# Half-row buffer sharing, early output gating in the delta-rule heads, and one-step-ahead operand splitting in the seven-product matmuls

A Trainium2 kernel in Tile, reviewed for correctness before it was run.

## The reference

~~~python
import jax, jax.numpy as jnp
from jax import lax
import numpy as np
D_MODEL = 1024
BATCH = 1
SEQ = 1024
DEPTH = 1
N_META = 16
CHUNK = 64
META_PAD = (-N_META) % CHUNK
DN_HEADS = 8
DN_DK = 128
DN_DV = 128
DN_QK = DN_HEADS * DN_DK
DN_VW = DN_HEADS * DN_DV
DN_CONV = 5
SC_WIDTH = 1024
SC_CONV = 3
D_FF = -(-8 * D_MODEL // (3 * 256)) * 256
RMS_EPS = 1e-6
L2_EPS = 1e-6
SPLIT_SIZES = [DN_QK, DN_QK, DN_VW, DN_VW, 2 * DN_HEADS, 2 * DN_HEADS,
               SC_WIDTH, SC_WIDTH, SC_WIDTH, D_MODEL, D_MODEL]
W_IN_COLS = sum(SPLIT_SIZES)
SPLIT_POINTS = list(np.cumsum(SPLIT_SIZES)[:-1].tolist())
kernel_name = "hybrid_deltanet_shortconv_encoder"
def rmsnorm(x, w):
    xf = x.astype(jnp.float32)
    y = xf * lax.rsqrt(jnp.mean(xf * xf, axis=-1, keepdims=True) + RMS_EPS)
    return (y * w.astype(jnp.float32)).astype(x.dtype)
def l2norm(t):
    return t * lax.rsqrt(jnp.sum(t * t, axis=-1, keepdims=True) + L2_EPS)
def depthwise_conv_centred(x, w):
    K, C = w.shape
    r = K // 2
    return lax.conv_general_dilated(
        x, w[:, None, :].astype(x.dtype), window_strides=(1,), padding=[(r, r)],
        dimension_numbers=("NWC", "WIO", "NWC"), feature_group_count=C)
def chunk_gated_delta_rule(q, k, v, g, beta):
    Bsz, T, H, dk = q.shape
    dv = v.shape[-1]
    N = T // CHUNK
    def chunks(t):
        return t.reshape(Bsz, N, CHUNK, H, t.shape[-1]).transpose(0, 1, 3, 2, 4)
    q, k, v = chunks(q), chunks(k), chunks(v)
    g = g.reshape(Bsz, N, CHUNK, H).transpose(0, 1, 3, 2)
    beta = beta.reshape(Bsz, N, CHUNK, H).transpose(0, 1, 3, 2)
    g = jnp.cumsum(g, axis=-1)
    tri = jnp.tril(jnp.ones((CHUNK, CHUNK), dtype=bool))
    strict = jnp.tril(jnp.ones((CHUNK, CHUNK), dtype=bool), -1)
    decay = jnp.exp(jnp.where(tri, g[..., :, None] - g[..., None, :], -jnp.inf))
    kk = jnp.einsum("bnhid,bnhjd->bnhij", k, k)
    lmat = jnp.where(strict, beta[..., :, None] * kk * decay, 0.0)
    a = lmat + jnp.eye(CHUNK, dtype=lmat.dtype)
    rhs = jnp.concatenate([v * beta[..., None], k * (beta * jnp.exp(g))[..., None]], axis=-1)
    sol = lax.linalg.triangular_solve(a, rhs, left_side=True, lower=True, unit_diagonal=True)
    u, w = sol[..., :dv], sol[..., dv:]
    qk = jnp.einsum("bnhid,bnhjd->bnhij", q, k) * decay
    q_dec = q * jnp.exp(g)[..., None]
    g_last = g[..., -1]
    k_dec = k * jnp.exp(g_last[..., None] - g)[..., None]
    xs = tuple(jnp.moveaxis(t, 1, 0) for t in (qk, q_dec, k_dec, u, w, jnp.exp(g_last)))
    def step(S, inp):
        qk_c, qd_c, kd_c, u_c, w_c, gl_c = inp
        v_new = u_c - jnp.einsum("bhcd,bhde->bhce", w_c, S)
        o_c = (jnp.einsum("bhcd,bhde->bhce", qd_c, S)
               + jnp.einsum("bhij,bhje->bhie", qk_c, v_new))
        S = S * gl_c[..., None, None] + jnp.einsum("bhcd,bhce->bhde", kd_c, v_new)
        return S, o_c
    S0 = jnp.zeros((Bsz, H, dk, dv), jnp.float32)
    _, o = lax.scan(step, S0, xs)
    return o.transpose(1, 0, 3, 2, 4).reshape(Bsz, T, H, dv)
def gated_deltanet_bidir(q, k, v, z, b_raw, a_raw, conv_w, A_log, dt_bias, norm_w):
    Bsz, L, _ = q.shape
    f32 = jnp.float32
    qkv = jax.nn.silu(depthwise_conv_centred(jnp.concatenate([q, k, v], axis=-1), conv_w)).astype(f32)
    qc, kc, vc = jnp.split(qkv, [DN_QK, 2 * DN_QK], axis=-1)
    qc = l2norm(qc.reshape(Bsz, L, DN_HEADS, DN_DK)) * (DN_DK ** -0.5)
    kc = l2norm(kc.reshape(Bsz, L, DN_HEADS, DN_DK))
    vc = vc.reshape(Bsz, L, DN_HEADS, DN_DV)
    beta = jax.nn.sigmoid(b_raw.astype(f32)).reshape(Bsz, L, 2, DN_HEADS)
    g = -jnp.exp(A_log.astype(f32)) * jax.nn.softplus(
        a_raw.astype(f32).reshape(Bsz, L, 2, DN_HEADS) + dt_bias.astype(f32))
    def pad(t):
        return jnp.pad(t, [(0, 0), (META_PAD, 0)] + [(0, 0)] * (t.ndim - 2))
    qp, kp, vp, bp, gp = pad(qc), pad(kc), pad(vc), pad(beta), pad(g)
    o_fwd = chunk_gated_delta_rule(qp, kp, vp, gp[:, :, 0], bp[:, :, 0])
    def flip(t):
        return jnp.flip(t, axis=1)
    o_bwd = flip(chunk_gated_delta_rule(flip(qp), flip(kp), flip(vp), flip(gp[:, :, 1]), flip(bp[:, :, 1])))
    o = (o_fwd + o_bwd)[:, META_PAD:]
    o = o * lax.rsqrt(jnp.mean(o * o, axis=-1, keepdims=True) + RMS_EPS) * norm_w.astype(f32)
    o = o * jax.nn.silu(z.reshape(Bsz, L, DN_HEADS, DN_DV).astype(f32))
    return o.reshape(Bsz, L, DN_VW).astype(z.dtype)
def setup_inputs(seed: int = 0) -> dict:
    key = jax.random.key(seed)
    ks = jax.random.split(key, 20)
    f32 = jnp.float32
    def nrm(k, shape, scale):
        return jax.random.normal(k, shape, f32) * scale
    x = jax.random.normal(ks[0], (BATCH, SEQ, D_MODEL), f32)
    meta_tokens = nrm(ks[1], (N_META, D_MODEL), 1.0)
    norm1_w = 1.0 + nrm(ks[2], (DEPTH, D_MODEL), 0.02)
    w_in = nrm(ks[3], (DEPTH, D_MODEL, W_IN_COLS), D_MODEL ** -0.5)
    dn_conv_w = nrm(ks[4], (DEPTH, DN_CONV, DN_QK * 2 + DN_VW), DN_CONV ** -0.5)
    A_log = jnp.log(jax.random.uniform(ks[5], (DEPTH, 2, DN_HEADS), f32, 1.0, 16.0))
    dt = jnp.exp(jax.random.uniform(ks[6], (DEPTH, 2, DN_HEADS), f32, np.log(1e-3), np.log(1e-1)))
    dt_bias = dt + jnp.log(-jnp.expm1(-dt))
    dn_norm_w = 1.0 + nrm(ks[7], (DEPTH, DN_DV), 0.02)
    sc_conv_w = nrm(ks[8], (DEPTH, SC_CONV, SC_WIDTH), SC_CONV ** -0.5)
    w_branch_dn = nrm(ks[9], (DEPTH, DN_VW, D_MODEL), DN_VW ** -0.5)
    w_branch_sc = nrm(ks[10], (DEPTH, SC_WIDTH, D_MODEL), SC_WIDTH ** -0.5)
    w_out = nrm(ks[11], (DEPTH, D_MODEL, D_MODEL), D_MODEL ** -0.5)
    norm2_w = 1.0 + nrm(ks[12], (DEPTH, D_MODEL), 0.02)
    w_gate_up = nrm(ks[13], (DEPTH, D_MODEL, 2 * D_FF), D_MODEL ** -0.5)
    w_down = nrm(ks[14], (DEPTH, D_FF, D_MODEL), D_FF ** -0.5)
    final_norm_w = 1.0 + nrm(ks[15], (D_MODEL,), 0.02)
    return {"x": x, "meta_tokens": meta_tokens, "norm1_w": norm1_w, "w_in": w_in,
            "dn_conv_w": dn_conv_w, "A_log": A_log, "dt_bias": dt_bias, "dn_norm_w": dn_norm_w,
            "sc_conv_w": sc_conv_w, "w_branch_dn": w_branch_dn, "w_branch_sc": w_branch_sc,
            "w_out": w_out, "norm2_w": norm2_w, "w_gate_up": w_gate_up, "w_down": w_down,
            "final_norm_w": final_norm_w}
def reference(x, meta_tokens, norm1_w, w_in, dn_conv_w, A_log, dt_bias, dn_norm_w,
              sc_conv_w, w_branch_dn, w_branch_sc, w_out, norm2_w, w_gate_up, w_down,
              final_norm_w):
    Bsz = x.shape[0]
    meta = jnp.broadcast_to(meta_tokens[None].astype(x.dtype), (Bsz, N_META, x.shape[-1]))
    h_res = jnp.concatenate([meta, x], axis=1)
    for l in range(DEPTH):
        h = rmsnorm(h_res, norm1_w[l])
        proj = h @ w_in[l]
        (q, k, v, z, b_raw, a_raw, sc_b, sc_c, sc_x, gate_a, gate_b) = jnp.split(proj, SPLIT_POINTS, axis=-1)
        o_dn = gated_deltanet_bidir(q, k, v, z, b_raw, a_raw, dn_conv_w[l], A_log[l], dt_bias[l], dn_norm_w[l])
        y_a = o_dn @ w_branch_dn[l]
        y_b = (sc_b * depthwise_conv_centred(sc_c * sc_x, sc_conv_w[l])) @ w_branch_sc[l]
        merged = jax.nn.sigmoid(gate_a) * y_a + jax.nn.sigmoid(gate_b) * y_b
        h_res = h_res + merged @ w_out[l]
        h2 = rmsnorm(h_res, norm2_w[l])
        gu = h2 @ w_gate_up[l]
        h_res = h_res + (jax.nn.silu(gu[..., :D_FF]) * gu[..., D_FF:]) @ w_down[l]
    out = rmsnorm(h_res, final_norm_w)
    return out[:, N_META:]
_drawn_inputs = setup_inputs
def setup_inputs(seed=0):
    import zlib
    import numpy as np
    out = dict(_drawn_inputs(seed))
    spreads = {}
    factors = {'meta_tokens': 3.73,
     'norm1_w': 2.724,
     'dn_norm_w': 29.639,
     'norm2_w': 13.373,
     'final_norm_w': 8.189}
    for name, (base, spread) in spreads.items():
        noise = np.random.default_rng([zlib.crc32(name.encode()), seed]).standard_normal(out[name].shape)
        drawn = base * np.exp(spread * noise) if base else spread * noise
        out[name] = __import__('jax').numpy.asarray(drawn.astype(out[name].dtype))
    for name, factor in factors.items():
        out[name] = (out[name] * factor).astype(out[name].dtype)
    return out
~~~

## The kernel before

This version passed the check below.

Parts that the change does not touch are left out, as marked.

~~~python
from contextlib import ExitStack
import concourse.bass as bass
import concourse.tile as tile
from concourse import mybir
from concourse.masks import make_identity
from concourse._compat import with_exitstack
F32 = mybir.dt.float32
F32R = mybir.dt.float32r
I32 = mybir.dt.int32
AF = mybir.ActivationFunctionType
ALU = mybir.AluOpType
PSUM = bass.MemoryType.PSUM
DRAM = bass.MemoryType.DRAM
P = 128
D = 1024
KT = 8
SEQ = 1024
META = 16
L = SEQ + META
C0 = 48
LP = C0 + L
H = 8
NC = 8
FF = 2816
NF = FF // P
EPS = 1e-6
NEG = -1e30
OQ, OK, OV, OZ, OBA, OSB, OSC, OSX, OGA, OGB = (
    0, 1024, 2048, 3072, 4096, 4128, 5152, 6176, 7200, 8224)
class Clock:
# ... lines 31 to 35 left out
    def region(self, ap):
# ... lines 37 to 52 left out
        return key, p, p + a[0][1], lo, lo + 1 + sum(s * (n - 1) for s, n in a[1:])
    def known(self, ap, write=False, e=None):
        key, p0, p1, lo, hi = self.region(ap)
        t = self.free.get(key, 0.0) if write else 0.0
# ... lines 57 to 163 left out
class Engine:
    def __init__(self, engine, name, clock):
        self.engine, self.name, self.clock = engine, name, clock
    def __getattr__(self, op):
# ... lines 168 to 173 left out
class Engines:
    def __init__(self, nc, clock):
        for field, name in (("tensor", "pe"), ("vector", "dve"), ("scalar", "act"), ("gpsimd", "pool"), ("sync", "sp")):
            setattr(self, field, Engine(getattr(nc, field), name, clock))
@with_exitstack
def encoder_layer(ctx: ExitStack, tc: tile.TileContext, x, meta, norm1_w, w_in,
# ... lines 180 to 186 left out
    keep = ctx.enter_context(tc.tile_pool(name="keep", bufs=1))
    keep.tile([P, 24], F32, name="pad")
    wp = ctx.enter_context(tc.tile_pool(name="wp", bufs=2))
    ap_ = ctx.enter_context(tc.tile_pool(name="ap", bufs=1))
    ps = ctx.enter_context(tc.tile_pool(name="ps", bufs=3, space=PSUM))
    dr = ctx.enter_context(tc.tile_pool(name="dr", bufs=1, space=DRAM))
# ... lines 193 to 196 left out
    def s4(n=1024):
        return tp.tile([P, 1024], F32, tag="s4", name=uid("s4"), bufs=4)[:, :n]
    def psm():
        return ps.tile([P, 512], F32, tag="m", name=uid("pm"), bufs=3)
    def psd():
        return ps.tile([P, 512], F32, tag="e", name=uid("pe"), bufs=2)
    def pss():
        return ps.tile([P, 512], F32, tag="d", name=uid("pd"), bufs=2)
    def psv():
        lock["bank"] = ps.tile([P, 512], F32, tag="v", name=uid("pv"), bufs=1)
# ... lines 207 to 211 left out
    ident = keep.tile([P, P], F32, name="ident")
    make_identity(tc.nc, ident)
    mm = nc.tensor.matmul
    def transpose(dst, src, n=P):
        nc.tensor.transpose(dst, src, ident[:n, :n])
    def split(hi, lo, src):
# ... lines 218 to 220 left out
    def rawtile(shape):
        raw_slots.append(raw_slots.pop(0))
        pool, tag = raw_slots[-1]
        return pool.tile(shape, F32, tag=tag, name=uid("raw"), bufs=1)
    def wtiles(shape):
        return [wp.tile(shape, F32R, tag=g, name=uid(g), bufs=2) for g in ("wh", "wl")]
# ... lines 227 to 246 left out
    minus_half = keep.tile([P, 9], F32, name="minus_half")
# ... lines 248 to 253 left out
    RD = D ** -0.5
    def rms_scale(pool, src, p, tag, junk):
        ss = pool.tile([P, 2], F32, tag=tag, name=uid(tag), bufs=3)
# ... lines 257 to 261 left out
    def norm_T(t, rs, hn):
        if t == KT - 1:
            diag = tp.tile([P, P], F32, tag="diag", name=uid("diag"), bufs=1)
# ... lines 265 to 292 left out
    p_d = [dr.tile([P, SEQ], F32, name=f"p_d{i}") for i in range(KT)]
    yc_d = [dr.tile([P, SEQ], F32, name=f"yc_d{i}") for i in range(KT)]
    ta_d = [dr.tile([P, SEQ], F32, name=f"ta_d{i}") for i in range(KT)]
    tb_d = [dr.tile([P, SEQ], F32, name=f"tb_d{i}") for i in range(KT)]
    z_d = [dr.tile([P, SEQ], F32, name=f"z_d{i}") for i in range(H)]
    o_d = [dr.tile([P, SEQ], F32, name=f"o_d{i}") for i in range(KT)]
    xn_d = [dr.tile([P, D], F32, name=f"xn_d{i}") for i in range(KT)]
    cols = keep.tile([P, 25], F32, name="cols")
    def low(shape, dtype=F32R):
        return [ap_.tile([P, n, *shape], dtype, tag=f"al{i}", name=uid("al")) for i, n in enumerate((4, 2, 2))]
# ... lines 303 to 305 left out
    high_tiles = [ap_.tile([P, 4, LP], F32R, tag=f"ah{i}", name=f"hTh{i}") for i in range(2)]
    hx = eighths(high_tiles), eighths(low_tiles)
    ph1 = ctx.enter_context(ExitStack())
    c1 = ph1.enter_context(tc.tile_pool(name="c1", bufs=1))
    d1 = ph1.enter_context(tc.tile_pool(name="d1", bufs=1))
    HALF = ((0, 520), (520, 520))
    QCH = ((0, 336), (336, 320), (656, 384))
    QUERY = ((14, 322), *QCH[1:])
    HOP, DEP = 150, 127
    T = clock.T
# ... lines 316 to 321 left out
    def A():
        return on("act")
    def after(*aps):
        return max(clock.known(x) for x in aps) + 495
    class Job:
# ... lines 327 to 337 left out
    spent = {"conv": 0.0, "short": 0.0, "fs": 0.0, "norm": 0.0}
    def enqueue(lane, gen):
        j = Job(gen)
        if not lanes[lane]:
            spent[lane] = max(spent[lane], min(spent.values()))
        lanes[lane].append(j)
        return j
    def force(job):
        lock["forced"] = True
        for q in lanes.values():
# ... lines 348 to 353 left out
    WEIGHT = {"conv": 1.0, "short": 1.0, "fs": 4.0, "norm": 0.1}
    rest = []
    t_h = {n: dr.tile([P, 4, 512], F32, name=f"sum_{n}") for n in ("T1", "T2", "T3", "T4")}
    def block_sums():
        a, b = (d1.tile([P, 2, L], F32, tag="kq", name=uid("tt"), bufs=3).rearrange("p a t -> p (a t)")[:, :2048]
# ... lines 359 to 381 left out
    def pump():
        while T["dve"] <= T["pe"] + 700:
# ... lines 384 to 396 left out
            if len(cand) > 1 and "short" in cand:
                cand.remove("short")
            k = min(cand, key=lambda q: spent[q])
            T["dve"] = max(now, lanes[k][0].ready)
            spent[k] += lanes[k][0].step() * WEIGHT[k]
            if lanes[k][0].done:
# ... lines 403 to 421 left out
    def run_late(flush=False):
        while late and (flush or late[0][0] <= T["pe"]):
            late.pop(0)[1]()
    raws = []
    def row_buffer():
        if len(raws) >= 3:
            force(raws[-3])
        return d1.tile([P, 1044], F32, tag="ra", name=uid("ra"), bufs=3)
    def half_buffer():
        return d1.tile([P, 512], F32, tag="rb", name=uid("rb"), bufs=1)
    def conv_buffer():
        return d1.tile([P, 512], F32, tag="yb", name=uid("yb"), bufs=1)
    def conv_job(raw, dst, col, st_, first):
        for h0, hn in ((first, 520 - first), HALF[1]):
            acc = dst[:, h0:h0 + hn]
            while st_["rows"] < h0 + hn + 4:
                yield max(T["pe"], T["dve"]) + 300
            yield after(raw[:, h0:h0 + hn + 4], acc)
            for t in (0, 1, 3, 4):
                nc.vector.scalar_tensor_tensor(out=acc, in0=raw[:, h0 + t:h0 + t + hn], scalar=wc[:, t, col:col + 1],
                                               in1=acc, op0=ALU.mult, op1=ALU.add)
                V()
                yield T["dve"] + DEP
            while lock["exp"] and not lock["forced"]:
                yield max(T["pe"], T["dve"]) + 200
            nc.scalar.activation(acc, acc, AF.Silu)
            t = A()
        yield t
    def u_qkv(h, i, w):
        st_ = heads[h]
        col = (8 + h, h, 16 + h)[i]
        raw = None
        sub = {"rows": 0}
        for ci, (t0, n) in enumerate(QUERY if i == 1 else QCH):
            po = psm()
            yield from dense_steps(po, w, hx, t0, n, sweep=(h == i == ci == 0))
            if raw is None:
                if i == 0:
                    while freed < h - 2:
                        T["pe"] += 100
                        yield
                    st_["kq"] = d1.tile([P, 2, L], F32, tag="kq", name=uid("kq"), bufs=3)
                    st_["vT"] = d1.tile([P, L], F32, tag="vT", name=uid("vT"), bufs=2)
                dst = (st_["kq"][:, 0], st_["kq"][:, 1], st_["vT"])[i]
                raw = row_buffer()
                if i != 1:
                    nc.gpsimd.memset(raw[:, 0:2], 0.0)
                nc.gpsimd.memset(raw[:, L + 2:L + 4], 0.0)
            def evict(raw=raw, dst=dst, po=po, t0=t0, n=n, ci=ci):
                nc.scalar.copy(raw[:, 2 + t0:2 + t0 + n], po[:, :n])
                nc.scalar.activation(dst[:, t0:t0 + n], po[:, :n], AF.Copy, scale=wc[:, 2, col:col + 1])
                sub["rows"] = 2 + t0 + n if ci < 2 else L + 4
            later(pe(), evict)
            if ci == 1:
                job = enqueue("conv", conv_job(raw, dst, col, sub, META if i == 1 else 0))
                raws.append(job)
        key = ("tk", "tq", "tv")[i]
        def watch():
            return job.done
        st_[key] = watch
    def short_job(cx, j, ycs):
        for i in range(2):
            yc = conv_buffer()
            ycs.append(yc)
            nc.scalar.activation(yc[:, :512], cx[:, 1 + 512 * i:513 + 512 * i], AF.Copy, scale=cols[:, j:j + 1])
            yield A()
            for t in range(1, 3):
                nc.vector.scalar_tensor_tensor(out=yc[:, :512], in0=cx[:, 1 + t + 512 * i:1 + t + 512 * i + 512],
                                               scalar=cols[:, 8 * t + j:8 * t + j + 1], in1=yc[:, :512],
                                               op0=ALU.mult, op1=ALU.add)
                V()
                yield T["dve"] + DEP
            nc.sync.dma_start(yc_d[j][:, 512 * i:512 * i + 512], yc[:, :512])
    def u_short(j, i, w):
        st_ = shorts[j]
        if i < 2:
            for t0, n in ((14, 322), (336, 320), (656, 384)):
                po = psm()
                yield from dense_steps(po, w, hx, t0, n)
                if "cx" not in st_:
                    st_["cx"] = row_buffer()
                    nc.gpsimd.memset(st_["cx"][:, 1026:1028], 0.0)
                    raws.append(Job(iter(())))
                sl = st_["cx"][:, t0 - 14:t0 - 14 + n]
                def evict(sl=sl, po=po, n=n):
                    if i == 0:
                        nc.scalar.copy(sl, po[:, :n])
                    else:
                        nc.vector.tensor_tensor(out=sl, in0=po[:, :n], in1=sl, op=ALU.mult)
                later(pe(), evict)
            if i == 1:
                run_late(True)
                st_["yc"] = []
                st_["job"] = enqueue("short", short_job(st_["cx"], j, st_["yc"]))
                raws[st_["ri"]] = st_["job"]
            else:
                st_["ri"] = len(raws) - 1
        else:
            force(shorts[-1]["job"])
            run_late(True)
            ycs = [half_buffer(), conv_buffer()]
            for i2 in range(2):
                nc.sync.dma_start(ycs[i2], yc_d[j][:, 512 * i2:512 * i2 + 512])
            for i2 in range(2):
                po = psm()
                yield from dense_steps(po, w, hx, META + 512 * i2, 512)
                def evict(yc=ycs[i2], po=po, i2=i2):
                    nc.vector.tensor_tensor(out=yc, in0=po, in1=yc, op=ALU.mult)
                    nc.sync.dma_start(p_d[j][:, 512 * i2:512 * i2 + 512], yc)
                later(pe(), evict)
    def u_z(h, w):
        for i in range(2):
            po = psm()
            yield from dense_steps(po, w, hx, META + 512 * i, 512)
            def evict(po=po, i=i):
                th = half_buffer()[:, :512]
                nc.scalar.activation(th, po, AF.Silu)
                nc.sync.dma_start(z_d[h][:, 512 * i:512 * i + 512], th)
            later(pe(), evict)
    def cs(c):
        return slice(META + c * P, META + (c + 1) * P)
    B = lambda b: slice(32 * b, 32 * b + 32)
    def fs_job(h, fN, fP):
        for j in range(31):
            n = 31 - j
            r = j // 2 + 1
            tm = dn.tile([P, 136], F32, tag="tm", name=uid("tm"), bufs=1)
# ... lines 549 to 564 left out
    def take(who):
        while lock["scan"] is not None:
            yield T["pe"] + 100
        lock["scan"] = who
        if lock["bank"] is not None:
            yield clock.known(lock["bank"], True, "pe") + 45
    def g_decay(h, st_):
        st_["exp"] = {}
        PQ = st_["PQ"] = PQs[h % 2]
# ... lines 574 to 598 left out
    def g_norm(h, st_):
        kq = st_["kq"]
        kT, qT = kq[:, 0], kq[:, 1]
        small = dn.tile([P, 9, 11], F32, tag="small", name=uid("small"), bufs=3)
# ... lines 603 to 606 left out
        kn = dn.tile([P, 9, P], F32, tag="kn", name=uid("kn"), bufs=3)
        st_["kn"] = kn
        def square(src, dst, p=P):
            jk = dn.tile([P, P], F32, tag="jk", name=uid("jk"))
            nc.scalar.activation(jk[:p], src, AF.Square, accum_out=dst)
            return A()
        def tok(c2):
            pt = psd().rearrange("p (c a d) -> p c a d", c=2, a=2)
            for c in range(2):
# ... lines 616 to 628 left out
        Nm = dn.tile([META, META], F32, tag="Nm", name=uid("Nm"), bufs=2)
# ... lines 630 to 663 left out
        NP = st_["NP"] = NPs[h % 2]
        PQ = st_["PQ"]
# ... lines 666 to 689 left out
    def g_meta(h, st_):
        Nm = st_["Nm"]
        ndm = dr.tile([META, META], F32, tag="ndm", name=uid("ndm"), bufs=2)
        mN = dn.tile([P, META, META], F32, tag="mN", name=uid("mN"))[:META]
# ... lines 694 to 701 left out
        for j in range(META - 1):
            tm = dn.tile([META, META], F32, tag="tmm", name=uid("tm"))[:, j + 1:]
# ... lines 704 to 706 left out
    def g_inv(h, st_):
        NP = st_["NP"]
        yield from take("inv")
        E = psv().rearrange("p (d c i) -> p d c i", d=2, c=NC)
        fN = dn.tile([P, 2, 512], F32, tag="fN", name=uid("fN")).rearrange("p a (j i) -> p (a j) i", i=32)
        fP = dn.tile([P, 16, 32], F32, tag="fP", name=uid("fP"))
# ... lines 713 to 732 left out
        XT = dn.tile([P, 2, 512], F32, tag="fN", name=uid("XT"))
        Z = XT[:, 0].rearrange("p (d c i) -> p d c i", d=2, c=NC)
# ... lines 735 to 739 left out
        W = dn.tile([P, 16, 32], F32, tag="fP", name=uid("W")).rearrange("p (d c) i -> p d c i", d=2)
# ... lines 741 to 744 left out
        T2 = dn.tile([P, NC, 32], F32, tag="T2", name=uid("T2"))
# ... lines 746 to 815 left out
    def g_scan(h, st_):
# ... lines 817 to 825 left out
        O = st_["O"] = dn.tile([P, NC, P], F32, tag="o", name=uid("o"), bufs=2)
# ... lines 827 to 830 left out
        w = dn.tile([P, P], F32, tag="w0", name=uid("w"))
# ... lines 832 to 835 left out
        S0 = dn.tile([P, P], F32, tag="S0", name=uid("S"), bufs=2)
        nc.vector.tensor_copy(S0, bank[:, 1])
        yield V()
        S = [S0, None]
        seen = set()
        for i in range(NC):
# ... lines 842 to 851 left out
            for d in act_:
                c = cd[d]
                r0[d] = dn.tile([P, P], F32, tag=f"r{d}", name=uid("r0"))
# ... lines 855 to 867 left out
            for d in range(2):
                c = cd[d]
                w[d] = dn.tile([P, P], F32, tag=f"w{d}", name=uid("w"))
                nc.scalar.activation(w[d], b1[:, 2 + d], AF.Copy, scale=ce[:, c, d:d + 1])
            for d in range(2):
                c = cd[d]
                v2[d] = dn.tile([P, P], F32, tag=f"v2{d}", name=uid("v2"))
# ... lines 875 to 884 left out
            if i < NC - 1:
                yield t
                for d in range(2):
                    Sn = dn.tile([P, P], F32, tag=f"S{d}", name=uid("S"), bufs=2)
# ... lines 889 to 899 left out
            for d in range(2):
# ... lines 901 to 908 left out
                if first:
                    nc.scalar.activation(oacc[c], b2[:, d], AF.Copy, scale=eg)
                    A()
                else:
# ... lines 913 to 915 left out
            for c, d, first in adds:
                nc.vector.tensor_tensor(out=oacc[c], in0=b2[:, 2 + d], in1=oacc[c], op=ALU.add)
                if not first:
                    jk = dn.tile([P, P], F32, tag="jk", name=uid("jk"))
                    nc.scalar.activation(jk, oacc[c], AF.Square, accum_out=sso[:, c:c + 1])
            yield t
    def g_out(h, st_):
# ... lines 923 to 933 left out
        yield A()
        job = enqueue("norm", norm())
        while not job.done:
            yield T["pe"] + 300
        yield after(y)
        for c4 in range(2):
            oT = O[:, 4 * c4:4 * c4 + 4]
            for c in range(4):
                nc.scalar.activation(oacc[4 * c4 + c], oacc[4 * c4 + c], AF.Copy, scale=y[:, 4 * c4 + c:4 * c4 + c + 1])
                t = A()
            scaled_heads += c4
            yield t
            yield from take("out")
            pt = vbank()
            for c in range(4):
                transpose(pt[:, c], oacc[4 * c4 + c])
            yield pe()
            nc.scalar.activation(oT, pt, AF.Copy, scale=cols[:, 24:25])
            t = A()
            lock["scan"] = None
            nc.sync.dma_start(o_d[h][:, c4 * 512:(c4 + 1) * 512].rearrange("p (c t) -> p c t", c=4), oT)
            yield t
    heads = [dict() for _ in range(H)]
    shorts = [dict() for _ in range(8)]
    qkv_units = [(off + h * P, lambda w, h=h, i=i: u_qkv(h, i, w), h, i)
                 for h in range(H) for i, off in enumerate((OK, OQ, OV))]
# ... lines 960 to 964 left out
    NEAR = 1
# ... lines 966 to 981 left out
    def split_part(u, i, must=True):
        k = slice(4 * (i // 2), 4 * (i // 2) + 4)
        if not must and clock.known(u[1][0][:, k] if i % 2 else u[2]) > max(T["pe"], T[("act", "dve")[i % 2]]):
            return
        u[3][0] = i + 1
# ... lines 987 to 1044 left out
    with tc.tile_pool(name="st", bufs=1) as st:
        w1row = st.tile([P, D], F32, name="w1row")
        warm = st.tile([P, 1], F32, name="warm")
        nc.gpsimd.memset(warm, 0.0)
        nc.scalar.activation(warm, warm, AF.Square)
        baT = d1.tile([P, L], F32, tag="vT", name="baT", bufs=2)[:64]
        wba = st.tile([P, KT, 64], F32R, name="wba")
        raw_ba = st.tile([P, KT, 32], F32, name="wba_raw")
        rows = st.tile([P, 2, P], F32, name="rows")
        wc = c1.tile([P, 5, 24], F32, name="wc")
        xs = [st.tile([P, D], F32, name=f"xr{t}") for t in range(9)]
        jk = st.tile([P, D], F32, name="jk_first")
        rss = [st.tile([P, 2], F32, name=f"rs{t}") for t in range(9)]
# ... lines 1058 to 1216 left out
    beta, negG2, negEG, ed, eGl, eG = (c1.tile([P, 9, 16], F32, name=n) for n in ("beta", "negG2", "negEG", "ed", "eGl", "eG"))
    Dm = c1.tile([META, 8, META], F32, name="Dm")
    grow = dr.tile([8, 9, 2, P], F32, name="grow")
    def g_gates():
        small_v = V
        scratch = vS.rearrange("p a b -> p (a b)")
        BA = scratch[:, 0:288].rearrange("p (c n) -> p c n", c=9)
        a_, e_, z_, z2, sr = (scratch[:, 288 + 144 * i:432 + 144 * i].rearrange("p (c n) -> p c n", c=9) for i in range(5))
        dtb, alg = (c1.tile([P, 16], F32, name=n) for n in ("dtb", "alg"))
# ... lines 1226 to 1310 left out
    dn = ph1.enter_context(tc.tile_pool(name="dn", bufs=1))
    vS = dn.tile([P, 9, P], F32, name="vS")
    NPs, PQs = ([dn.tile([P, NC, 2, P], F32, name=f"{n}{i}") for i in range(2)] for n in ("NP", "PQ"))
    tris = NPs[0].rearrange("p c d i -> p (c d) i")
    mask2 = c1.tile([P, 2, P], F32, name="mask2")
# ... lines 1316 to 1331 left out
    meta_inv = [dn.tile([P, P], F32, name=f"meta_inv{i}") for i in range(2)]
    for m_ in meta_inv:
        nc.gpsimd.memset(m_, 0.0)
    SPL = 4
# ... lines 1336 to 1367 left out
    tp = ctx.enter_context(tc.tile_pool(name="tp", bufs=1))
    def big(tag, shape, dtype=F32R):
        return tp.tile(shape, dtype, tag=tag, name=uid(tag))
    mg = [None, None]
    lo, hi = slice(0, 512), slice(512, 1024)
    halves = (lo, hi)
    add = lambda out, a, b: nc.vector.tensor_tensor(out=out, in0=a, in1=b, op=ALU.add)
    slots = {"b0": tp, "b1": tp, "b2": tp, "b3": tp, "mB": tp, "mA": tp, "al0": ap_, "ah0": ap_, "ah1": ap_}
    def pair(tag):
        return slots[tag].tile([P, 4, D], F32, tag=tag, name=uid("pair"))
    def block(dst, w, r, c):
        nc.sync.dma_start(dst, w[512 * c:512 * c + 512, halves[r]].rearrange("(k p) n -> p k n", p=P))
    def by_two(f, out, a, b):
        for k in (slice(0, 2), slice(2, 4)):
            f(out[:, k], a[:, k], b[:, k])
    ring = [(tp, ("raw0", "raw1")), (wp, ("wh", "wl")), (wp, ("raw0", "raw1")), (wp, ("wh", "wl"))]
    steps_done = 0
    def halved(pr, k, n):
# ... lines 1386 to 1388 left out
        h_, l_ = (pool.tile([P, D], F32R, tag=g, name=uid(g), bufs=2 if g[0] == "w" else 1) for g in tags)
        split(h_[:, :n], l_[:, :n], pr[:, k, :n])
        return h_, l_
    def snap(n):
        keep_ = ap_.tile([P, 4, 512], F32, tag=("al1", None, "al2", "al1")[n], name=uid("snap"))
        return [keep_[:, t] for t in range(4)]
    def seven(pairs, X, Y, tok, evict, between, moving={}, snap=snap, last_first=False):
        p1s = u2s = p5s = None
        ready = []
        for n, (key, bank, first) in enumerate((("A", X, True), ("B", Y, True), ("C", X, False), ("D", Y, True),
                                                ("E", X, False), ("F", Y, False), ("G", X, False))):
            for f in between[n][0]:
                f()
            for k in range(4):
                h_, l_ = ready.pop(0) if ready else halved(pairs[key], k, 512 if key in moving else D)
                bh, bl = moving[key](k) if key in moving else (h_[:, hi], l_[:, hi])
                for t in range(4):
                    c = slice(t * P, t * P + P)
                    for j, (a, b) in enumerate(((h_, bh), (h_, bl), (l_, bh))):
                        fresh = first and k == j == 0
                        mm(bank[t], a[:, c], b, start=fresh, stop=first and k == 3 and j == 2,
                           skip_group_check=not first)
                for f in between[n][1 + k]:
                    f()
            if n in (0, 2, 3):
                keep_ = snap(n)
                for t in range(4):
                    nc.scalar.copy(keep_[t], bank[t])
# ... lines 1417 to 1422 left out
            elif n == 6:
                evict(1, tok[0], bank, None)
            else:
                if last_first and n == 5:
                    ready = [halved(pairs["G"], k, D) for k in range(4)]
                evict(*((0, tok[0], bank, p1s), (1, tok[1], bank, p5s), (0, tok[1], bank, u2s))[(1, 4, 5).index(n)])
    def p_block(dst, kh, half):
        for k in range(4):
            nc.sync.dma_start(dst[:, k], p_d[4 * kh + k][:, halves[half]])
    L_ = lambda d, key: d[key][:, :, lo]
    R_ = lambda d, key: d[key][:, :, hi]
    w_gate = {"a": w_in[:, OGA:OGA + D], "b": w_in[:, OGB:OGB + D]}
    gb = {k: pair(t) for k, t in zip("ABCDEG", ("b0", "b1", "b2", "b3", "mB", "mA"))}
    gb["F"] = gb["B"]
    ga, sc, dn_ = {}, {}, {}
    def t_block(d, key, n):
        nc.sync.dma_start(R_(d, key), t_h[n])
    def g_block(d, key, r, c):
        block(L_(d, key), w_gate["b" if d is gb else "a"], r, c)
    def new(d, key, tag):
        d[key] = pair(tag)
    front = [
        lambda: (g_block(gb, "A", 0, 0), g_block(gb, "E", 1, 0)),
        lambda: (g_block(gb, "C", 1, 1), g_block(gb, "B", 0, 1), t_block(gb, "C", "T2")),
        lambda: (by_two(sub, L_(gb, "E"), L_(gb, "A"), L_(gb, "E")), t_block(gb, "D", "T1"), t_block(gb, "E", "T3")),
        lambda: (by_two(sub, L_(gb, "C"), L_(gb, "C"), L_(gb, "E")), by_two(add, L_(gb, "D"), L_(gb, "C"), L_(gb, "A")),
                 g_block(gb, "G", 1, 1), t_block(gb, "G", "T4"))]
    front.pop(0)()
    yc = s4(SEQ)
    nc.sync.dma_start(yc, yc_d[7])
    for i in range(2):
        po = psany()
        dense(po, cover[1], hx, C0 + META + 512 * i, 512)
        nc.vector.tensor_tensor(out=yc[:, halves[i]], in0=po, in1=yc[:, halves[i]], op=ALU.mult)
        front.pop(0)()
    nc.sync.dma_start(p_d[7], yc)
    for f in front:
        f()
    raw_slots.extend((tp, f"raw{i}") for i in range(2))
    bank_m = [psm(), psm(), psm(), psd()]
    bank_d = [psd(), pss(), pss(), psv()]
    def states(r, half):
        c = slice(C0 + META + 512 * half, C0 + META + 512 * half + 512)
        return lambda k: tuple(x[4 * r + k][:, c] for x in hx)
    def pieces(n=4):
        return [t[:, halves[i]] for t in (s4() for _ in range(n // 2)) for i in range(2)]
    def evict_gate(dst):
        def evict(r, half, bank, plus):
            for t in range(4):
                if plus is None:
                    if t % 2 == 0:
                        two = pieces(2)
                    x_ = two[t % 2]
                    nc.scalar.activation(x_, bank[t], AF.Tanh, scale=0.5)
                else:
                    x_ = plus[t]
                    add(x_, bank[t], x_)
                    nc.scalar.activation(x_, x_, AF.Tanh, scale=0.5)
                nc.sync.dma_start(dst[4 * r + t][:, halves[half]], x_)
        return evict
    def times_z(j):
        o_ = big("w2", [P, D], F32)
        nc.sync.dma_start(o_, o_d[j])
        for h_ in halves:
            z_ = tp.tile([P, 512], F32, tag="t2", name=uid("t2"), bufs=2)
            nc.sync.dma_start(z_, z_d[j][:, h_])
            nc.vector.tensor_tensor(out=o_[:, h_], in0=o_[:, h_], in1=z_, op=ALU.mult)
        nc.sync.dma_start(o_d[j], o_)
    during_gb = [
        [[], [], [], [], []],
        [[lambda: (new(ga, "A", "b0"), g_block(ga, "A", 0, 0))], [], [], [], []],
        [[], [lambda: by_two(sub, L_(gb, "F"), L_(gb, "B"), L_(gb, "C"))], [], [], []],
        [[lambda: (new(ga, "E", "b2"), g_block(ga, "E", 1, 0), t_block(ga, "E", "T3"))], [], [], [], []],
        [[lambda: (new(ga, "C", "b3"), g_block(ga, "C", 1, 1), t_block(ga, "C", "T2"))], [],
         [lambda: by_two(sub, L_(ga, "E"), L_(ga, "A"), L_(ga, "E"))], [], []],
        [[lambda: (new(ga, "D", "mB"), t_block(ga, "D", "T1"))], [], [],
         [lambda: by_two(sub, L_(ga, "C"), L_(ga, "C"), L_(ga, "E"))], []],
        [[lambda: (new(ga, "B", "b1"), g_block(ga, "B", 0, 1), ga.update(F=ga["B"]))], [],
         [lambda: by_two(add, L_(ga, "D"), L_(ga, "C"), L_(ga, "A"))], [], []]]
    during_ga = [
        [[lambda: (new(ga, "G", "mA"), g_block(ga, "G", 1, 1), t_block(ga, "G", "T4"))], [], [], [], []],
        [[lambda: (new(sc, "A", "b0"), block(L_(sc, "A"), w_bsc, 0, 0), p_block(R_(sc, "A"), 0, 0))], [], [], [], []],
        [[], [lambda: by_two(sub, L_(ga, "F"), L_(ga, "B"), L_(ga, "C"))], [], [], []],
        [[lambda: (new(sc, "E", "b2"), block(L_(sc, "E"), w_bsc, 1, 0), p_block(R_(sc, "E"), 0, 1))], [], [], [], []],
        [[lambda: (new(sc, "C", "b3"), block(L_(sc, "C"), w_bsc, 1, 1), p_block(R_(sc, "C"), 1, 1))], [],
         [lambda: by_two(sub, L_(sc, "E"), L_(sc, "A"), L_(sc, "E"))], [], []],
        [[lambda: new(sc, "D", "mB")], [lambda: by_two(sub, R_(sc, "D"), R_(sc, "E"), R_(sc, "A"))],
         [lambda: by_two(sub, R_(sc, "E"), R_(sc, "C"), R_(sc, "E"))],
         [lambda: by_two(sub, L_(sc, "C"), L_(sc, "C"), L_(sc, "E"))], []],
        [[lambda: (new(sc, "B", "b1"), block(L_(sc, "B"), w_bsc, 0, 1), p_block(R_(sc, "B"), 1, 0))],
         [lambda: by_two(add, R_(sc, "C"), R_(sc, "E"), R_(sc, "A"))],
         [lambda: by_two(add, L_(sc, "D"), L_(sc, "C"), L_(sc, "A"))], [], []]]
    for j in range(H):
        during_gb[1 + j // 2][2 + 2 * (j % 2)].append(lambda j=j: times_z(j))
    for d, X, Y, dst, during in ((gb, bank_m, bank_d, tb_d, during_gb), (ga, bank_d, bank_m, ta_d, during_ga)):
        seven(d, X, Y, (0, 1), evict_gate(dst), during, {"A": states(0, 0), "B": states(1, 0), "F": states(1, 1)},
              lambda n: pieces())
    def sc_late():
        PF, PG = sc["F"], sc["G"] = pair("ah0"), pair("ah1")
        p_block(PF[:, :, hi], 1, 1)
        block(PG[:, :, lo], w_bsc, 1, 1)
    def gate_half(src, j, half, ths):
        if j % 2 == 0:
            ths.append(s4())
        th = ths[-1][:, halves[j % 2]]
        nc.sync.dma_start(th, src[j][:, halves[half]])
        return th
    def evict_sc(r, half, bank, plus):
        ths = []
        for t in range(4):
            th = gate_half(tb_d, 4 * r + t, half, ths)
            if mg[r] is None:
                mg[r] = big(("mA", "mB")[r], [P, 4, SEQ], F32)
            x_ = bank[t]
            if plus is not None:
                x_ = plus[t]
                add(x_, bank[t], x_)
            nc.vector.scalar_tensor_tensor(out=mg[r][:, t, halves[half]], in0=th, scalar=1.0, in1=x_,
                                           op0=ALU.add, op1=ALU.mult)
    def evict_dn(r, half, bank, plus):
        ths = []
        for t in range(4):
            th = gate_half(ta_d, 4 * r + t, half, ths)
            x_ = bank[t]
            if plus is not None:
                x_ = plus[t]
                add(x_, bank[t], x_)
            nc.vector.scalar_tensor_tensor(out=th, in0=th, scalar=1.0, in1=x_, op0=ALU.add, op1=ALU.mult)
            m_ = mg[r][:, t, halves[half]]
            add(m_, m_, th)
    def o_block(key, kh, half):
        for k in range(4):
            nc.sync.dma_start(dn_[key][:, k, hi], o_d[4 * kh + k][:, halves[half]])
    w_part = lambda key, r, c: block(dn_[key][:, :, lo], w_bdn, r, c)
    none = [[], [], [], [], []]
    during_sc = [
        [[sc_late], [], [], [], []],
        [[lambda: (new(dn_, "A", "b0"), w_part("A", 0, 0), o_block("A", 0, 1))],
         [lambda: by_two(sub, L_(sc, "F"), L_(sc, "B"), L_(sc, "C"))], [],
         [lambda: by_two(sub, R_(sc, "G"), R_(sc, "B"), R_(sc, "C"))], []],
        [[lambda: (new(dn_, "F", "al0"), o_block("F", 1, 0))],
         [lambda: (new(dn_, "E", "b1"), w_part("E", 1, 0), o_block("E", 0, 0))], [], [], []],
        [[lambda: (new(dn_, "C", "b3"), w_part("C", 1, 1))], [lambda: by_two(sub, L_(dn_, "E"), L_(dn_, "A"), L_(dn_, "E"))], [],
         [lambda: by_two(sub, R_(dn_, "E"), R_(dn_, "F"), R_(dn_, "E"))], []],
        [[], [lambda: by_two(add, R_(dn_, "C"), R_(dn_, "E"), R_(dn_, "A"))], [],
         [lambda: by_two(sub, L_(dn_, "C"), L_(dn_, "C"), L_(dn_, "E"))], []],
        [[lambda: (new(dn_, "B", "b2"), w_part("B", 0, 1), o_block("B", 1, 1))], [], [], [], []],
        [[lambda: new(dn_, "D", "ah0")], [], [], [], []]]
    seven(sc, bank_m, bank_d, (0, 1), evict_sc, during_sc)
    wo = {}
    def wo_tiles(g, tags):
        wo[g] = [big(t, [P, 4, D]) for t in tags]
    def wo_row(j):
        raw = s4(D)
# ... lines 1577 to 1585 left out
    during_dn = [
        [[lambda: (new(dn_, "G", "ah1"), w_part("G", 1, 1))], [lambda: by_two(add, L_(dn_, "D"), L_(dn_, "C"), L_(dn_, "A"))], [],
         [lambda: by_two(sub, R_(dn_, "D"), R_(dn_, "F"), R_(dn_, "C"))], []],
        [[], [lambda: by_two(sub, L_(dn_, "F"), L_(dn_, "B"), L_(dn_, "C"))], [],
         [lambda: by_two(sub, R_(dn_, "G"), R_(dn_, "B"), R_(dn_, "C"))], []],
        none,
        [[lambda: wo_tiles(0, ("b0", "b3"))], [lambda: wo_row(0)], [lambda: wo_row(1)], [lambda: wo_row(2)], []],
        [[], [lambda: wo_row(3)], [lambda: wo_tiles(1, ("b2", "b1"))], [lambda: wo_row(4)], []],
        none,
        [[out_tile, lambda: wo_row(5)], [], [lambda: wo_row(6)], [lambda: wo_row(7)], []]]
    seven(dn_, bank_d, bank_m, (1, 0), evict_dn, during_dn, last_first=True)
    woh, wol = ([wo[j // 4][i][:, j % 4] for j in range(KT)] for i in range(2))
    rot["i"] = 7
    wrow = big("w2", [P, D], F32)
    nc.sync.dma_start(wrow, norm2_w[0:1, :].broadcast_to([P, D]))
    b_hl = [ap_.tile([P, 2, 4, 512], F32R, tag=f"ah{i}", name=f"b_hl{i}") for i in range(2)]
# ... lines 1602 to 1630 left out
    act_d = [dr.tile([P, SEQ], F32, name=f"act_d{j}") for j in range(NF)]
    HK = NF // 2
    t_d = [dr.tile([P, 2, D], F32, name=f"t_d{k}") for k in range(HK)]
    s_d = [dr.tile([P, 4, 512], F32, name=f"s_d{k}") for k in range(HK)]
# ... lines 1635 to 1678 left out
    def down_sums(k, behind=None):
        r = ap_.tile([P, 2, D], F32, tag="al2", name=uid("sums"))
# ... lines 1681 to 1695 left out
    NR = 5
# ... lines 1697 to 1702 left out
    def operands(a, b, k):
# ... lines 1704 to 1710 left out
        else:
            if rings is None:
                rings = eighths([ap_.tile([P, 4, D], F32R, tag=f"ah{i}", name=f"ring_h{i}") for i in range(2)]), eighths(low([D]))
# ... lines 1714 to 1739 left out
    p1_2 = [tp.tile([P, 512], F32, tag="t2", name=uid("t2"), bufs=2) for _ in range(2)]
# ... lines 1741 to 1748 left out
    for j in range(NF):
        if j == 1:
            s_hl[1] = ap_.tile([P, 2, 2, KT, P], F32R, tag="al0", name="s_hl1")
            u_hl[1] = ap_.tile([P, 2, 4, P], F32R, tag="al1", name="u_hl1")
# ... lines 1753 to 1762 left out
        if j >= HK:
            k = j - HK
            a11, a21 = (tp.tile([P, 512], F32, tag="t2", name=uid("t2"), bufs=2) for _ in range(2))
# ... lines 1766 to 1811 left out
    def finish(t, put_off=False):
        ss = keep.tile([P, 4], F32, tag="ss3", name=uid("ss3"), bufs=2)
# ... lines 1814 to 1840 left out
    def finish_last(kept, put_off):
        r, o_ = rows[7], out[7 * P:8 * P]
        ss = keep.tile([P, 4], F32, tag="ss3", name=uid("ss3"), bufs=2)
# ... lines 1844 to 1856 left out
    for n, (a, b, bank) in enumerate((("A11", "B11", bank_x), ("A12", "B21", bank_y), ("S2", "T2", bank_x), ("S1", "T1", bank_y),
# ... lines 1858 to 1869 left out
        for t in range(4):
# ... lines 1871 to 1884 left out
            if n == 4:
                sq = half_ss[4 + t] = keep.tile([P, 1], F32, name=f"sq{t}")
# ... lines 1887 to 1893 left out
_INS = ["x", "meta_tokens", "norm1_w", "w_in", "dn_conv_w", "A_log", "dt_bias", "dn_norm_w", "sc_conv_w",
        "w_branch_dn", "w_branch_sc", "w_out", "norm2_w", "w_gate_up", "w_down", "final_norm_w"]
def kernel(**inputs):
# ... lines 1897 to 1902 left out
    for name in _INS:
        a = _np.ascontiguousarray(inputs[name])
        arrays[f"in_{name}_dram"] = a
        args.append(nc.dram_tensor(f"in_{name}_dram", a.shape, mybir.dt.from_np(a.dtype), kind="ExternalInput").ap())
    args.append(nc.dram_tensor("out_0_dram", (1, SEQ, D), F32, kind="ExternalOutput").ap())
# ... lines 1908 to 1912 left out
~~~

## The change

The change multiplies each head's normalised output by silu(z) while it is evacuated from PSUM in `g_out`, so the later `times_z` pass with its extra DRAM round trip goes away. The two 2 KiB scratch buffers become one pool of two halves, `rb0` and `rb1`, with a held set, shared by the short convolution, the z projection and the output stage. In `seven`, the hi/lo split of the next operand is issued right after the current group of matmuls, across product boundaries and, through `then`, across successive calls. This lets the vector engine prepare operands before the tensor engine needs them.

~~~diff
--- before.py
+++ after.py
@@ -426,12 +426,22 @@
     def row_buffer():
         if len(raws) >= 3:
             force(raws[-3])
         return d1.tile([P, 1044], F32, tag="ra", name=uid("ra"), bufs=3)
-    def half_buffer():
-        return d1.tile([P, 512], F32, tag="rb", name=uid("rb"), bufs=1)
-    def conv_buffer():
-        return d1.tile([P, 512], F32, tag="yb", name=uid("yb"), bufs=1)
+    held_halves = set()
+    next_half = [0]
+    def free_halves():
+        return [i for i in (next_half[0], 1 - next_half[0]) if i not in held_halves]
+    def half_buffer(hold=False):
+        if not free_halves():
+            force(shorts[-1]["job"])
+        i = free_halves()[0]
+        next_half[0] = 1 - i
+        t = d1.tile([P, 512], F32, tag=f"rb{i}", name=uid("rb"), bufs=1)
+        if hold:
+            held_halves.add(i)
+            return t, i
+        return t
     def conv_job(raw, dst, col, st_, first):
         for h0, hn in ((first, 520 - first), HALF[1]):
             acc = dst[:, h0:h0 + hn]
             while st_["rows"] < h0 + hn + 4:
@@ -478,12 +488,14 @@
         key = ("tk", "tq", "tv")[i]
         def watch():
             return job.done
         st_[key] = watch
-    def short_job(cx, j, ycs):
+    def short_job(cx, j):
         for i in range(2):
-            yc = conv_buffer()
-            ycs.append(yc)
+            while not free_halves():
+                yield T["pe"] + 200
+            yc, held = half_buffer(True)
+            yield max(clock.known(yc, True), after(cx))
             nc.scalar.activation(yc[:, :512], cx[:, 1 + 512 * i:513 + 512 * i], AF.Copy, scale=cols[:, j:j + 1])
             yield A()
             for t in range(1, 3):
                 nc.vector.scalar_tensor_tensor(out=yc[:, :512], in0=cx[:, 1 + t + 512 * i:1 + t + 512 * i + 512],
@@ -491,8 +503,9 @@
                                                op0=ALU.mult, op1=ALU.add)
                 V()
                 yield T["dve"] + DEP
             nc.sync.dma_start(yc_d[j][:, 512 * i:512 * i + 512], yc[:, :512])
+            held_halves.discard(held)
     def u_short(j, i, w):
         st_ = shorts[j]
         if i < 2:
             for t0, n in ((14, 322), (336, 320), (656, 384)):
@@ -510,25 +523,27 @@
                         nc.vector.tensor_tensor(out=sl, in0=po[:, :n], in1=sl, op=ALU.mult)
                 later(pe(), evict)
             if i == 1:
                 run_late(True)
-                st_["yc"] = []
-                st_["job"] = enqueue("short", short_job(st_["cx"], j, st_["yc"]))
+                st_["job"] = enqueue("short", short_job(st_["cx"], j))
                 raws[st_["ri"]] = st_["job"]
             else:
                 st_["ri"] = len(raws) - 1
         else:
             force(shorts[-1]["job"])
             run_late(True)
-            ycs = [half_buffer(), conv_buffer()]
             for i2 in range(2):
-                nc.sync.dma_start(ycs[i2], yc_d[j][:, 512 * i2:512 * i2 + 512])
-            for i2 in range(2):
+                while not free_halves():
+                    T["pe"] += 100
+                    yield
+                yc, held = half_buffer(True)
+                nc.sync.dma_start(yc, yc_d[j][:, 512 * i2:512 * i2 + 512])
                 po = psm()
                 yield from dense_steps(po, w, hx, META + 512 * i2, 512)
-                def evict(yc=ycs[i2], po=po, i2=i2):
+                def evict(yc=yc, held=held, po=po, i2=i2):
                     nc.vector.tensor_tensor(out=yc, in0=po, in1=yc, op=ALU.mult)
                     nc.sync.dma_start(p_d[j][:, 512 * i2:512 * i2 + 512], yc)
+                    held_halves.discard(held)
                 later(pe(), evict)
     def u_z(h, w):
         for i in range(2):
             po = psm()
@@ -536,8 +551,9 @@
             def evict(po=po, i=i):
                 th = half_buffer()[:, :512]
                 nc.scalar.activation(th, po, AF.Silu)
                 nc.sync.dma_start(z_d[h][:, 512 * i:512 * i + 512], th)
+                heads[h]["z"] = i
             later(pe(), evict)
     def cs(c):
         return slice(META + c * P, META + (c + 1) * P)
     B = lambda b: slice(32 * b, 32 * b + 32)
@@ -935,10 +951,17 @@
         job = enqueue("norm", norm())
         while not job.done:
             yield T["pe"] + 300
         yield after(y)
+        while not heads[h].get("z"):
+            yield T["pe"] + 300
         for c4 in range(2):
             oT = O[:, 4 * c4:4 * c4 + 4]
+            while not free_halves():
+                yield T["pe"] + 200
+            z_, held = half_buffer(True)
+            yield clock.known(z_, True)
+            nc.sync.dma_start(z_, z_d[h][:, c4 * 512:(c4 + 1) * 512])
             for c in range(4):
                 nc.scalar.activation(oacc[4 * c4 + c], oacc[4 * c4 + c], AF.Copy, scale=y[:, 4 * c4 + c:4 * c4 + c + 1])
                 t = A()
             scaled_heads += c4
@@ -946,11 +969,13 @@
             yield from take("out")
             pt = vbank()
             for c in range(4):
                 transpose(pt[:, c], oacc[4 * c4 + c])
-            yield pe()
-            nc.scalar.activation(oT, pt, AF.Copy, scale=cols[:, 24:25])
-            t = A()
+            yield max(pe(), after(z_))
+            nc.vector.scalar_tensor_tensor(out=oT, in0=pt, scalar=cols[:, 24:25], in1=z_.rearrange("p (c t) -> p c t", c=4),
+                                           op0=ALU.mult, op1=ALU.mult)
+            t = V()
+            held_halves.discard(held)
             lock["scan"] = None
             nc.sync.dma_start(o_d[h][:, c4 * 512:(c4 + 1) * 512].rearrange("p (c t) -> p c t", c=4), oT)
             yield t
     heads = [dict() for _ in range(H)]
@@ -1391,11 +1416,21 @@
         return h_, l_
     def snap(n):
         keep_ = ap_.tile([P, 4, 512], F32, tag=("al1", None, "al2", "al1")[n], name=uid("snap"))
         return [keep_[:, t] for t in range(4)]
-    def seven(pairs, X, Y, tok, evict, between, moving={}, snap=snap, last_first=False):
+    ready = []
+    def seven(pairs, X, Y, tok, evict, between, moving={}, snap=snap, last_first=False, then=None):
         p1s = u2s = p5s = None
-        ready = []
+        def split_next(n, k):
+            n, k = n + (k == 3), (k + 1) % 4
+            if n == 7:
+                if then:
+                    ready.append(halved(then[0]["A"], 0, then[1]))
+                return
+            key = "ABCDEFG"[n]
+            if not ready:
+                ready.extend(halved(pairs[key], q, 512 if key in moving else D)
+                             for q in (range(4) if last_first and n == 6 else (k,)))
         for n, (key, bank, first) in enumerate((("A", X, True), ("B", Y, True), ("C", X, False), ("D", Y, True),
                                                 ("E", X, False), ("F", Y, False), ("G", X, False))):
             for f in between[n][0]:
                 f()
@@ -1407,8 +1442,9 @@
                     for j, (a, b) in enumerate(((h_, bh), (h_, bl), (l_, bh))):
                         fresh = first and k == j == 0
                         mm(bank[t], a[:, c], b, start=fresh, stop=first and k == 3 and j == 2,
                            skip_group_check=not first)
+                split_next(n, k)
                 for f in between[n][1 + k]:
                     f()
             if n in (0, 2, 3):
                 keep_ = snap(n)
@@ -1422,10 +1458,8 @@
                     p5s = keep_
             elif n == 6:
                 evict(1, tok[0], bank, None)
             else:
-                if last_first and n == 5:
-                    ready = [halved(pairs["G"], k, D) for k in range(4)]
                 evict(*((0, tok[0], bank, p1s), (1, tok[1], bank, p5s), (0, tok[1], bank, u2s))[(1, 4, 5).index(n)])
     def p_block(dst, kh, half):
         for k in range(4):
             nc.sync.dma_start(dst[:, k], p_d[4 * kh + k][:, halves[half]])
@@ -1479,16 +1513,8 @@
                     add(x_, bank[t], x_)
                     nc.scalar.activation(x_, x_, AF.Tanh, scale=0.5)
                 nc.sync.dma_start(dst[4 * r + t][:, halves[half]], x_)
         return evict
-    def times_z(j):
-        o_ = big("w2", [P, D], F32)
-        nc.sync.dma_start(o_, o_d[j])
-        for h_ in halves:
-            z_ = tp.tile([P, 512], F32, tag="t2", name=uid("t2"), bufs=2)
-            nc.sync.dma_start(z_, z_d[j][:, h_])
-            nc.vector.tensor_tensor(out=o_[:, h_], in0=o_[:, h_], in1=z_, op=ALU.mult)
-        nc.sync.dma_start(o_d[j], o_)
     during_gb = [
         [[], [], [], [], []],
         [[lambda: (new(ga, "A", "b0"), g_block(ga, "A", 0, 0))], [], [], [], []],
         [[], [lambda: by_two(sub, L_(gb, "F"), L_(gb, "B"), L_(gb, "C"))], [], [], []],
@@ -1511,13 +1537,11 @@
          [lambda: by_two(sub, L_(sc, "C"), L_(sc, "C"), L_(sc, "E"))], []],
         [[lambda: (new(sc, "B", "b1"), block(L_(sc, "B"), w_bsc, 0, 1), p_block(R_(sc, "B"), 1, 0))],
          [lambda: by_two(add, R_(sc, "C"), R_(sc, "E"), R_(sc, "A"))],
          [lambda: by_two(add, L_(sc, "D"), L_(sc, "C"), L_(sc, "A"))], [], []]]
-    for j in range(H):
-        during_gb[1 + j // 2][2 + 2 * (j % 2)].append(lambda j=j: times_z(j))
-    for d, X, Y, dst, during in ((gb, bank_m, bank_d, tb_d, during_gb), (ga, bank_d, bank_m, ta_d, during_ga)):
+    for d, X, Y, dst, during, then in ((gb, bank_m, bank_d, tb_d, during_gb, (ga, 512)), (ga, bank_d, bank_m, ta_d, during_ga, (sc, D))):
         seven(d, X, Y, (0, 1), evict_gate(dst), during, {"A": states(0, 0), "B": states(1, 0), "F": states(1, 1)},
-              lambda n: pieces())
+              lambda n: pieces(), then=then)
     def sc_late():
         PF, PG = sc["F"], sc["G"] = pair("ah0"), pair("ah1")
         p_block(PF[:, :, hi], 1, 1)
         block(PG[:, :, lo], w_bsc, 1, 1)
@@ -1567,9 +1591,9 @@
         [[], [lambda: by_two(add, R_(dn_, "C"), R_(dn_, "E"), R_(dn_, "A"))], [],
          [lambda: by_two(sub, L_(dn_, "C"), L_(dn_, "C"), L_(dn_, "E"))], []],
         [[lambda: (new(dn_, "B", "b2"), w_part("B", 0, 1), o_block("B", 1, 1))], [], [], [], []],
         [[lambda: new(dn_, "D", "ah0")], [], [], [], []]]
-    seven(sc, bank_m, bank_d, (0, 1), evict_sc, during_sc)
+    seven(sc, bank_m, bank_d, (0, 1), evict_sc, during_sc, then=(dn_, D))
     wo = {}
     def wo_tiles(g, tags):
         wo[g] = [big(t, [P, 4, D]) for t in tags]
     def wo_row(j):
~~~

## The check

The check is the build for the chip, then a run in the instruction-level simulator with its race detector on. The run must end, and the outputs must be finite and agree with the reference within bounds. The ways it can end:

A. it passes
B. a data race: two accesses to the same memory (SBUF, PSUM or DRAM) that nothing orders, a PSUM bank conflict among them
C. a semaphore race: a wait that different increments can meet, or an increment or clear that is not ordered with a wait and can change what the wait sees
D. deadlock or hang: instructions wait on each other for ever, whether the build finds the cycle, the simulator stops, or the run times out
E. NaN or inf turns up in an output or on the way
F. wrong values: finite, but they differ from the reference by more than the check allows
G. a read of memory that was never written or still holds another tile's data, or an access out of bounds
H. the build refuses the kernel: no space, an operand or instruction that the hardware rules do not allow, or a check of the builder such as low-precision accumulation
I. the chip stops the program with an error

## The review, before the run

**Early splits against late operand writes.** `split_next(n, k)` runs before `between[n][1 + k]`, so an operand written there for the very next step would be split stale. Every table was walked.
- gb: F is written at [2][1] and read from (4,3). All other gb operands are ready in `front`.
- ga: E is finished at gb[4][2], C at gb[5][3], D at gb[6][2] and F at ga[2][1]. G is loaded at ga[0][0].
- sc: R of D is written at ga[5][1], R of E at ga[5][2], L of C at ga[5][3], R of C at ga[6][1] and L of D at ga[6][2]. L of F is written at sc[1][1] and R of G at sc[1][3].
- dn: L and R of D are written at [0][1] and [0][3], and D is first split at (2,3). L of F is written at [1][1] and R of G at [1][3].

No write falls between a split's new place and its old one.

**Hand-over through `then`.**
- gb passes `(ga, 512)`. Only L of ga A is loaded and A is in `moving`, so 512 columns is right.
- ga passes `(sc, D)` and sc passes `(dn_, D)`. Both A pairs are fully loaded at [1][0] of the preceding call.
- `ready` holds one entry per step. With `last_first` it gets four at (5,3), which drain over n = 6. dn has no `then`, so nothing is left over.

**Split slots.** The ring has four slot pairs. A split one step ahead reuses the pair from four steps earlier, whose matmuls are already in the code. Four ahead at G existed before. No slot cycle appears.

**Half buffers.** Each tag has one slot.
- `short_job` holds its half until the store to `yc_d` is issued. `u_short` holds until its eviction, and `g_out` until the multiply.
- `u_z` takes a half, uses it and leaves with no yield between.
- So one tag's tiles never interleave in code order, and the framework orders their reuse. Space is unchanged, since 2 × 2 KiB replaces 2 × 2 KiB.

**z through DRAM.** `heads[h]["z"] = i` follows the store. The values 0 and None are both false, so `while not heads[h].get("z")` passes only after both halves are written in code order. The DRAM tile then carries the dependency.

**The fused multiply.**
- `in0=pt` is the only PSUM tensor input. The second, `z_.rearrange(...)`, is in SBUF. This respects the limit of one PSUM tensor input per VectorE instruction in the Trainium skill, "PSUM — Partial Sum Buffer".
- Shapes agree: [P, 4, 128] over tokens `c4*512 + c*128 + t`, with channels on partitions in both.
- The product o · norm_w · silu(z) is the same, and `o_d` now carries it for `o_block`.
- The bank lock is released after the vector read is issued, and the bank's next tile waits for that read.

**Generator liveness, the least trusted place.** `half_buffer()` in the `u_z` eviction calls `force(shorts[-1]["job"])` when both halves are held, then indexes `free_halves()[0]`.
- With `short_job` and one `g_out` holding, this works only if the last short job is already enqueued.
- With two `g_out` holders it would raise an error or spin.
- `short_job` polls with `T["pe"] + 200`, while other lane jobs use `max(T["pe"], T["dve"])`. If that poll were reached inside `pump`, it might not advance the clock.
- The short lane runs one job at a time. `u_short` forces all short jobs and flushes late evictions before it takes a half, and late evictions run first in, first out. So both halves should be busy against a short job only if two `g_out` calls overlap.
- `g_out` takes its half before `take("out")`, and the lock owner needs no half, so that wait ends.
- The z wait also needs `u_z(h)` to come early enough that scans and `freed` do not stall behind it. The unit order is not shown and is unchanged. This cannot be closed from the text.

Numerics are otherwise unchanged. No new uninitialised read was found.

A 0.68, B 0.03, C 0.01, D 0.12, E 0.01, F 0.04, G 0.02, H 0.08, I 0.01

Forecast: A.

## The result

The version passed the check. It also gave the right result on a Trainium2 chip.

## Which parts matter

Each of these was run through the same check:

- the change without its part at lines 1483 to 1571 (from `def times_z(j):`) of the kernel before: gave wrong values ("output 0 (1, 1024, 1024): relative error 8.110e-01 (under 2e-2 is asked for); farthest at (0, 298, 236): 4.560638427734375 for -30.543659210205078")

## Why

The gating is the one part that a run pins down. `g_out` now evacuates with `in0=pt, scalar=cols[:, 24:25], in1=z_.rearrange(...)`, so `o_d` already holds o · norm_w · silu(z). The old `times_z` would load `o_d`, multiply by `z_d` and store it back. The change without its part at lines 1483 to 1571 keeps `times_z` and its loop over `during_gb`, and it gave wrong values with relative error 8.110e-01.

The code explains that result as silu(z) applied twice. The same part also holds the `then` arguments. Without them `split_next` returns at `n == 7` with nothing appended, and the next call falls back to `halved`. That changes when the split is issued and not its operands. The run does not separate the two, but only the second z multiply changes a number.

The layout of the fused multiply agrees. Both inputs have channels on partitions and tokens at `c4*512 + c*128 + t`. Only `pt` lies in PSUM. The Trainium skill, "PSUM — Partial Sum Buffer", says a VectorE instruction given two PSUM tensor inputs reads the second as zeros.

The path of z through DRAM is ordered by code order. `heads[h]["z"] = i` comes after the store, and 0 is false. So `while not heads[h].get("z")` lets `g_out` on only after the store of the second half has been issued. Setting `True` at the first half would let `g_out` place its second load before that half's store, a read of unwritten DRAM (not run).

The early splits hold because no operand write lies between a split's new place and its old one.
- gb F is written at [2][1] and first split at (4,3).
- dn D is finished at [0][3] and first split at (2,3).
- sc G gets its right half at sc[1][3] and is first split at (5,3).

Had one of those writes stood in the slot just before its product's first step, the split would have read the operand before that write (not run).

Across calls, `then=(ga, 512)` splits only the columns that were loaded. For ga A only the left half is filled, because the other operand comes from `states`. A width of D would have read columns never loaded into that tile (not run). `then` carries the dictionary and looks up "A" late, after `new` has filled it.

`ready` now outlives a call and stays balanced. Each step after the first of gb, which finds the list empty, pops one entry, and `if not ready`, or `then` at the last step of a call, adds one. For `last_first` four are added at (5,3) and drain over product G. dn passes no `then`, so the list ends empty.

The half buffers keep one user at a time in code order. Each holder discards its index only after its last access is issued: the store to `yc_d`, the store to `p_d`, or the fused multiply. `u_z` takes, uses and leaves without a yield. Without the hold, another tile of the tag could be written in code before the first tile's last reader, a possible slot deadlock (not run).

Whether the generators always find a free half is not settled by the text, since the unit order and parts of `force` and `pump` are left out. The passing build shows that they do for this schedule.

## On a chip

A simulator pass alone would leave open whether the chip's own timing keeps the same result. Here the printed result says that the version was also right on a Trainium2 chip. Nothing shown tells how many runs that was or whether the change is faster.

## The review in hindsight

The forecast was right. The step that decided it was the walk of every operand table, ending in "No write falls between a split's new place and its old one", together with the count of entries in `ready`. The check on the fused multiply, "The product o · norm_w · silu(z) is the same", named the number that matters.

One point was left unsaid. The review treated the removal of `times_z` as a given and did not say that keeping it would gate by z twice. That is the only departure from this change that was run, and its failure could be read from `times_z` writing back to `o_d`.

The review gave 0.12 to a deadlock or hang and said of the wait for z, which rests on the unit order, that it "cannot be closed from the text". That was fair, because the scheduling lines it needed are left out. The pass answers it for this schedule only.

## What to carry to other kernels

When a factor is fused into an earlier stage, find the old place that applied it and check that it is gone: the run that kept the old stage gave wrong values with relative error 8.110e-01. When fusing at PSUM evacuation on VectorE, check that only one tensor input lies in PSUM, since the skill page says that a second is read as zeros without an error.
